# A change to a kernel

A Trainium2 kernel in Tile. Each change is traced through the code before it is run; then its result is given, and at the end why.

## The inputs

From the reference program:

~~~python
D_MODEL = 1024
BATCH = 1
SEQ = 512
DEPTH = 1
ATT_HEADS = 16
ATT_KV_HEADS = 2
ATT_HEAD_DIM = 64
WINDOW = 128
ATT_BLOCK = 128
SSD_EXPAND = 2
SSD_D_INNER = SSD_EXPAND * D_MODEL
SSD_HEAD_DIM = 64
SSD_HEADS = SSD_D_INNER // SSD_HEAD_DIM
SSD_GROUPS = 4
SSD_STATE = 128
SSD_CONV = 4
SSD_CHUNK = 128
FFN_HIDDEN = -(-8 * D_MODEL // (3 * 256)) * 256
LN_EPS = 1e-5
RMS_EPS = 1e-5
DEEPNORM_ALPHA = (2 * DEPTH) ** 0.25
DEEPNORM_BETA = (8 * DEPTH) ** -0.25
Q_DIM = ATT_HEADS * ATT_HEAD_DIM
KV_DIM = ATT_KV_HEADS * ATT_HEAD_DIM
BC_DIM = SSD_GROUPS * SSD_STATE
CONV_DIM = SSD_D_INNER + 2 * BC_DIM
IN_SIZES = (Q_DIM, KV_DIM, KV_DIM, SSD_D_INNER, SSD_D_INNER, BC_DIM, BC_DIM, SSD_HEADS, 2 * D_MODEL)
IN_DIM = sum(IN_SIZES)
kernel_name = 'hybrid_ssd_swa_sink_alibi_deepnorm'
~~~

The reference program's inputs, by name, type and shape:

~~~text
x: float32 [1, 512, 1024]
ln_in_g: float32 [1024]
ln_in_b: float32 [1024]
w_in: float32 [1, 1024, 8480]
conv_w: float32 [1, 4, 3072]
conv_b: float32 [1, 3072]
dt_bias: float32 [1, 32]
a_log: float32 [1, 32]
d_skip: float32 [1, 32]
ssd_norm_w: float32 [1, 2048]
att_sinks: float32 [1, 16]
w_ssd_out: float32 [1, 2048, 1024]
w_att_out: float32 [1, 1024, 1024]
w_mix_out: float32 [1, 1024, 1024]
ln_mix_g: float32 [1, 1024]
ln_mix_b: float32 [1, 1024]
w_ffn_gate: float32 [1, 1024, 2816]
w_ffn_up: float32 [1, 1024, 2816]
w_ffn_down: float32 [1, 2816, 1024]
ln_ffn_g: float32 [1, 1024]
ln_ffn_b: float32 [1, 1024]
~~~

## The kernel

This version passes the check below. Parts that the changes do not touch are left out, as marked.

~~~python
from contextlib import ExitStack
from functools import partial
import numpy as np
import concourse.bass as bass
import concourse.tile as tile
from concourse import mybir
from concourse.masks import make_identity
from concourse._compat import with_exitstack
F32 = mybir.dt.float32
F32R = mybir.dt.float32r
I32 = mybir.dt.int32
AF = mybir.ActivationFunctionType
ALU = mybir.AluOpType
AX = mybir.AxisListType
P = 128
S = 512
D = 1024
NT = S // P
KD = D // P
NQ = 8
NG = 4
NH = 32
NF = 22
EPS = 1e-5
ALPHA = 2.0 ** 0.25
BIG = 1e30
LAST = 7
RAW = 4
F_ATT = (2.0, 2.0, 0.5, 5.5, 1.0)
F_SSD = ((6.0, 6.0, 6.0), (6.0, 6.0, 6.0), (6.0, 6.0, 6.0), (5.0, 5.0, 5.0))
F_END = (12.0, 4.0, 8.0)
U_K, U_V, U_Q = 0, 1, 2
U_XBC = 10
U_Z = 34
U_GA = 50
U_GB = 58
U_YB = 66
U_YA = 74
U_MIX = 90
U_FG = 98
U_FU = 120
U_FD = 142
N_UNITS = 164
C_CW = 0
C_CB = 96
C_DS = 120
C_NW = 136
C_DTB = 152
C_LN = 153
N_COLS = 201
@with_exitstack
def kernel_body(
# ... lines 53 to 59 left out
    sinks: bass.AP,
    ln_in: bass.AP,
    ln_mix: bass.AP,
    ln_ffn: bass.AP,
    out: bass.AP,
):
    nc = tc.nc
    ctx.enter_context(tc.manual_schedule(engines={mybir.EngineType.PE}))
    PSUM = bass.MemoryType.PSUM
    def pool(name, bufs=1, **kw):
        return tc.tile_pool(name=name, bufs=bufs, reuse_waits="tile", **kw)
    def gap(pl, size):
        pl.tile([P, size // 4], F32, name="gap", tag=f"gap{size}")
    const = ctx.enter_context(pool("const"))
    wp = ctx.enter_context(pool("wp"))
    dram = ctx.enter_context(tc.tile_pool(name="dram", bufs=1, space=bass.MemoryType.DRAM))
    ident = const.tile([P, P], F32, name="ident")
    make_identity(nc, ident)
    tri = const.tile([P, P], F32, name="tri")
    nc.gpsimd.memset(tri, 1.0)
    nc.gpsimd.affine_select(
        out=tri, in_=tri, pattern=[[1, P]], compare_op=ALU.is_ge, fill=0.0,
        base=0, channel_multiplier=-1,
    )
    ones = const.tile([P, P], F32, name="ones")
    nc.gpsimd.memset(ones, 1.0)
    ones_r = const.tile([P, P], F32R, name="ones_r")
    nc.scalar.copy(out=ones_r, in_=ones)
    eps_t = const.tile([P, 1], F32, name="eps_t")
    nc.gpsimd.memset(eps_t, EPS)
    pc = const.tile([P, N_COLS], F32, name="pc")
    class Units:
        def __init__(self, order, ahead, slots):
            self.order, self.ahead, self.slots = order, ahead, slots
            self.raws, self.split, self.nload, self.nsplit, self.pos = {}, {}, 0, 0, 0
        def load(self, upto):
            while self.nload < min(upto, len(self.order)):
                w = wp.tile([P, D], F32, name="w_raw", tag="w_raw", bufs=RAW)
                nc.sync.dma_start(out=w, in_=wall[self.order[self.nload]])
                self.raws[self.nload] = w
                self.nload += 1
        def prepare(self, upto, eng=None, copy=None):
            while self.nsplit < min(upto, len(self.order)):
                self.load(self.nsplit + RAW)
                w = self.raws.pop(self.nsplit)
                slot = self.slots(self.nsplit, self.order[self.nsplit])
                if len(slot) == 2:
                    hi, lo = slot
                else:
                    pl, tag, bufs = slot
                    hi = pl.tile([P, D], F32R, name="w_hi", tag=tag + "h", bufs=bufs)
                    lo = pl.tile([P, D], F32R, name="w_lo", tag=tag + "l", bufs=bufs)
                (copy or nc.scalar.copy)(out=hi, in_=w)
                self.last = (eng or nc.vector).tensor_sub(out=lo, in0=w, in1=hi.bitcast(F32))
                self.split[self.nsplit] = (hi, lo)
                self.nsplit += 1
        def next(self, unit, kt=KD, ahead=None):
            assert self.order[self.pos] == unit, (self.pos, self.order[self.pos], unit)
            self.prepare(self.pos + (self.ahead if ahead is None else ahead))
            self.pos += 1
            return tuple(a.rearrange("p (k n) -> p k n", k=kt) for a in self.split.pop(self.pos - 1))
    def mm3(ps, lhs, rhs, start, stop):
        (lh, ll), (rh, rl) = lhs, rhs
        nc.tensor.matmul(ps, lh, rh, start=start, stop=False)
        nc.tensor.matmul(ps, lh, rl, start=False, stop=False)
        nc.tensor.matmul(ps, ll, rh, start=False, stop=stop)
    class Filler:
        def __init__(self):
            self.q, self.done, self.owed = [], set(), 0.0
        def add(self, name, gen):
            self.q.append((name, gen))
        def step(self):
            while self.q:
                name, gen = self.q[0]
                try:
                    next(gen)
                    return True
                except StopIteration:
                    self.q.pop(0)
                    self.done.add(name)
            return False
        def fill(self, us):
            self.owed += us / 0.65
            while self.owed >= 1.0 and self.step():
                self.owed -= 1.0
            self.owed = min(self.owed, 1.0)
        def need(self, name):
            while name not in self.done:
                if not self.step():
                    assert name in self.done, name
                self.owed -= 1.0
    def ln_stats(pl, src, between=None, cuts=(0, 512, 1024)):
        n = len(cuts) - 1
        st = pl.tile([P, 4, 6], F32, name="ln_st", tag="ln_st", bufs=2)[:, 0:n]
        for i in range(n):
            nc.vector.bn_stats(out=st[:, i], in_=src[:, cuts[i]:cuts[i + 1]])
            if i == 0 and between:
                between()
        mv = pl.tile([P, 2], F32, name="ln_mv", tag="ln_mv", bufs=3)
        nc.vector.bn_aggr(out=mv, in_=st)
        rs = pl.tile([P, 1], F32, name="ln_rs", tag="ln_rs", bufs=3)
        nc.scalar.activation(rs, mv[:, 1:2], AF.Sqrt, bias=eps_t, scale=1.0)
        return mv[:, 0:1], rs
    def normalize(src, mean, rs):
        nc.vector.tensor_scalar(
            out=src, in0=src, scalar1=mean, scalar2=rs, op0=ALU.subtract, op1=ALU.mult)
    def affine(src, dst, gb):
        first = nc.gpsimd.tensor_mul(dst, src, gb[:, 0])
        nc.gpsimd.tensor_add(dst, dst, gb[:, 1])
        return first
    def load_gb(gb, ap, eng=nc.sync):
        eng.dma_start(out=gb, in_=ap.unsqueeze(0).broadcast_to([P, 2, D]))
    def transposed_k(pp, f, srcs, k, ln, hi, lo, lo_eng, on_act=False, between=None):
        n = len(srcs) * P
        ps = pp.tile([P, n], F32, name="ps_tr", tag="ax")
        for i, t in enumerate(srcs):
            nc.tensor.transpose(ps[:, i * P:(i + 1) * P], t[:, k * P:(k + 1) * P], ident)
            if between:
                between(i)
        g = pc[:, C_LN + 16 * ln + k:C_LN + 16 * ln + k + 1]
        b = pc[:, C_LN + 16 * ln + 8 + k:C_LN + 16 * ln + 8 + k + 1]
        nc.scalar.activation(hi, ps, AF.Identity, bias=b, scale=g)
        if on_act:
            nc.scalar.activation(f, ps, AF.Identity, bias=b, scale=g)
        else:
            nc.vector.tensor_scalar(out=f, in0=ps, scalar1=g, scalar2=b, op0=ALU.mult, op1=ALU.add)
        return lo_eng.tensor_sub(out=lo, in0=f, in1=hi.bitcast(F32))
    def split_to(hi, lo, src):
        nc.scalar.copy(out=hi, in_=src)
        return nc.vector.tensor_sub(out=lo, in0=src, in1=hi.bitcast(F32))
    h_d = dram.tile([S, D], F32, name="h_d")
    a_d = dram.tile([P, P], F32, name="a_d")
    e_d = dram.tile([P, P], F32, name="e_d")
    def xbc(g):
        return [U_XBC + 16 + g, U_XBC + 20 + g] + [U_XBC + 4 * g + t for t in range(4)]
    x0 = xbc(0)
    order = [U_K, U_V, U_Q, U_Q + 1, U_Q + 2]
    for t in range(3, NQ):
        order += [x0.pop(0), U_Q + t]
    order += x0
    order += [U_GB + f for f in range(KD)]
    order += [U_YB + f for f in range(KD)]
    for g in range(NG):
        if g + 1 < NG:
            order += xbc(g + 1)
        order += [U_Z + 4 * g + t for t in range(4)]
# ... lines 206 to 208 left out
    units = Units(
        order, 3, lambda i, u: (kv_w[:, 2 * i], kv_w[:, 2 * i + 1]) if i < 2 else (wp, "w_", 3))
    p1 = ctx.enter_context(ExitStack())
    ph1 = p1.enter_context(pool("ph1"))
    psA = p1.enter_context(tc.tile_pool(name="psA", bufs=3, space=PSUM, reuse_waits="tile"))
    psX = p1.enter_context(tc.tile_pool(name="psX", bufs=5, space=PSUM, reuse_waits="tile"))
    hT_hi = ph1.tile([P, KD, S], F32R, name="hT_hi")
    hT_lo = ph1.tile([P, KD, S], F32R, name="hT_lo")
    filler = Filler()
    fill, need = filler.fill, filler.need
    def axt(shape, name):
        return psX.tile(shape, F32, name=name, tag="ax")
    def acc_tile(name):
        return psA.tile([P, S], F32, name=name, tag="mm")
    def product(unit, a_hi, a_lo, evac):
        ps = acc_tile("ps_mm")
        hi, lo = units.next(unit)
        for k in range(KD):
            mm3(ps, (hi[:, k], lo[:, k]), (a_hi[:, k], a_lo[:, k]), k == 0, k == KD - 1)
            if k == KD - 1:
                evac(ps)
            yield
    def cols(t):
        return t.rearrange("p (g j c t) -> p g j c t", g=NG, j=2, c=NT)
    dtv = const.tile([P, P], F32, name="dtv")
    dec = const.tile([P, P], F32, name="dec")
    cdec = const.tile([P, P], F32, name="cdec")
    nac = const.tile([P, P], F32, name="nac")
    gap(const, 32)
    def dt_chain(dtr, ps):
        nc.scalar.activation(dtr, ps[0:NH], AF.Identity, bias=pc[0:NH, C_DTB:C_DTB + 1], scale=1.0)
        nc.vector.tensor_add(dtr, dtr, ps[NH:2 * NH])
        yield
        w = ph1.tile([P, 9 * P], F32, name="dt_w", tag="tB")
        xd, ee, ss, s2, pl, dA, acT, eT, ea = (w[:, i * P:(i + 1) * P] for i in range(9))
        ea = ea[:, 0:NH]
        pst = axt([P, NT, NH], "ps_dtT")
        for c in range(NT):
            nc.tensor.transpose(pst[:, c], dtr[:, c * P:(c + 1) * P], ident[0:NH, 0:NH])
        xd5 = cols(xd)
        pst5 = pst.rearrange("p c (g t j) -> p g j c t", g=NG, t=4)
        for g in range(NG):
            nc.vector.tensor_copy(xd5[:, g], pst5[:, g])
        nc.vector.scalar_tensor_tensor(out=ee, in0=xd, scalar=-1.0, in1=xd, op0=ALU.mult, op1=ALU.min)
        first = nc.scalar.activation(ee, ee, AF.Exp)
        nc.vector.tensor_scalar_add(ss, ee, 2.0)
        nc.vector.reciprocal(ss, ss)
# ... lines 256 to 290 left out
    def g_xbc(g, i):
        if i < 2:
            unit_i = 16 + 4 * i + g
            dst = ph1.tile([P, S], F32, name="bc_f", tag="bc", bufs=4)
        else:
            unit_i = 4 * g + i - 2
            dst = ph1.tile([P, S], F32, name="xs_f", tag="xs", bufs=8)
        xbc_t[g, i] = dst
        def evac(ps):
            acc = ph1.tile([P, S], F32, name="cacc", tag="cacc", bufs=2) if g > 0 else dst
            cw = C_CW + 4 * unit_i
            nc.scalar.activation(
                acc, ps, AF.Identity, bias=pc[:, C_CB + unit_i:C_CB + unit_i + 1], scale=pc[:, cw + 3:cw + 4])
            for d in range(1, 4):
                nc.vector.scalar_tensor_tensor(
                    out=acc[:, d:], in0=ps[:, :S - d], scalar=pc[:, cw + 3 - d:cw + 4 - d],
                    in1=acc[:, d:], op0=ALU.mult, op1=ALU.add)
            if g > 0:
                nc.scalar.activation(dst, acc, AF.Silu)
        yield from product(U_XBC + unit_i, hT_hi, hT_lo, evac)
    at_stack = ExitStack()
    at = at_stack.enter_context(pool("att", side="right"))
    x_sb = at.tile([P, NT, D], F32, name="x_sb", tag="attT_lo")
    kv_w = at.tile([P, 4, D], F32R, name="kv_w", tag="attT_hi")
    wdt_sb = at.tile([P, KD, NH], F32, name="wdt_sb")
    wdt_r = at.tile([P, KD, P], F32R, name="wdt_r")
    wdt_hi, wdt_lo = wdt_r[:, :, 0:NH], wdt_r[:, :, NH:2 * NH]
    nc.gpsimd.memset(wdt_r[:, :, 2 * NH:].bitcast(F32), 0.0)
    kd = [at.tile([P, 2, S], F32R, name=f"kd{i}") for i in range(2)]
    v_sb = at.tile([P, NT, P], F32, name="v_sb")
    q_t = {}
    def evac_q(t, ps):
        q_t[t] = at.tile([P, 2, S], F32R, name="q_f", tag="q_f", bufs=2)
        for j in range(2):
            own, other = (slice(64 * h, 64 * h + 64) for h in (j, 1 - j))
            nc.scalar.mul(out=q_t[t][own, j], in_=ps[own], mul=0.125)
            nc.vector.scalar_tensor_tensor(
                out=q_t[t][other, j], in0=ps[own], scalar=0.125, in1=q_t[t][own, j].bitcast(F32),
                op0=ALU.mult, op1=ALU.subtract)
    def g_q(t):
        yield from product(U_Q + t, hT_hi, hT_lo, lambda ps: evac_q(t, ps))
    def g_gb(f):
        yield from product(
            U_GB + f, hT_hi, hT_lo, lambda ps: nc.scalar.copy(out=tB[:, f], in_=ps))
    def g_yb(f):
        yield from product(
            U_YB + f, attT_hi, attT_lo,
            lambda ps: nc.vector.tensor_tensor(out=tB[:, f], in0=tB[:, f], in1=ps, op=ALU.mult))
    def scores(t):
        kv, q = t // 4, q_t[t]
        bp = at.tile([P, 2, 2, P], F32, name="bp", tag="bp", bufs=2)
# ... lines 342 to 344 left out
        sc = at.tile([P, 2, NT, P], F32, name="sc", tag="sc", bufs=2)
# ... lines 346 to 351 left out
                    def keys(a):
                        return a.unsqueeze(1).broadcast_to([a.shape[0], 2, P]) if n == 0 else a
# ... lines 354 to 365 left out
        nm = at.tile([P, 2, NT], F32, name="nm", tag="nm", bufs=2)
# ... lines 367 to 370 left out
        es = at.tile([P, 2, NT], F32, name="es", tag="es", bufs=2)
# ... lines 372 to 374 left out
        sm = at.tile([P, 2, NT], F32, name="sm", tag="sm", bufs=2)
# ... lines 376 to 388 left out
    def weighted_values(t):
        kv, sc = t // 4, att_p.pop(t)
        pT = at.tile([P, 2, 7, P], F32, name="pT", tag="pT", bufs=1)
# ... lines 392 to 402 left out
        ps = axt([P, S], "ps_o")
# ... lines 404 to 421 left out
    rel_i = at.tile([P, 2, P], I32, name="rel_i")
    relm = at.tile([P, 2, P], F32, name="relm")
    beyond = at.tile([P, P], I32, name="beyond")
    def keep(a, past, fill):
        sign = 1 if past else -1
        nc.gpsimd.affine_select(
            out=a, in_=a, pattern=[[sign, P]], compare_op=ALU.is_ge, fill=fill, base=-int(past),
            channel_multiplier=-sign)
    nc.gpsimd.iota(rel_i, pattern=[[P, 2], [-1, P]], base=0, channel_multiplier=1)
    nc.gpsimd.tensor_copy(relm, rel_i)
    keep(relm[:, 0], False, 0.0)
    keep(relm[:, 1], True, 0.0)
    nc.gpsimd.tensor_add(relm[:, 1], relm[:, 1], relm[:, 0])
    keep(relm[:, 0], False, BIG)
    nc.gpsimd.memset(beyond.bitcast(F32), 1.0)
    keep(beyond.bitcast(F32), True, 0.0)
    for ti in range(NT):
        for o in range(2 if ti == 0 else 1):
            os = slice(o * 512, (o + 1) * 512) if ti == 0 else slice(0, D)
            nc.sync.dma_start(out=x_sb[:, ti, os], in_=x[ti * P:(ti + 1) * P, os])
    nc.sync.dma_start(out=wdt_sb, in_=wdt)
    nc.sync.dma_start(out=pc, in_=pcol)
    units.load(3)
    w = []
    ps_warm = acc_tile("ps_warm")[:, 0:P]
    ps = [axt([P, S], "ps_dt"), axt([P, S], "ps_k"), acc_tile("ps_v"), acc_tile("ps_q")]
    f_t = at.tile([P, 3, S], F32, name="f_t", tag="pT")
    x_t = [x_sb[:, ti] for ti in range(NT)]
    def warm_up(n):
        for _ in range(n):
            nc.tensor.transpose(ps_warm, ident, ident)
    def hT_tile(k, **kw):
        return transposed_k(psX, f_t[:, k % 3], x_t, k, 0, hT_hi[:, k], hT_lo[:, k], nc.vector, **kw)
    with tc.manual_schedule(engines={mybir.EngineType.DVE, mybir.EngineType.Activation}):
        nc.scalar.activation(at.tile([P, 1], F32, name="root"), eps_t, AF.Sqrt)
        warm_up(40)
        nmr = at.tile([P, NT + 1], F32, name="nmr")
        def row_scale(ti, mean, rs):
            nc.vector.reciprocal(rs, rs)
            nc.vector.scalar_tensor_tensor(
                out=nmr[:, ti:ti + 1], in0=mean, scalar=-1.0, in1=rs, op0=ALU.mult, op1=ALU.mult)
            nc.scalar.activation(x_t[ti], x_t[ti], AF.Identity, bias=nmr[:, ti:ti + 1], scale=rs)
        def act_stats(src):
            junk = f_t.rearrange("p a b -> p (a b)")[:, 0:D]
            mv = at.tile([P, 2], F32, name="ln_mv", tag="ln_mv", bufs=3)
            nc.scalar.activation(junk, src, AF.Identity, scale=1.0 / D, accum_out=mv[:, 0:1])
            nm = nmr[:, NT:NT + 1]
            nc.scalar.mul(out=nm, in_=mv[:, 0:1], mul=-1.0)
            nc.scalar.activation(junk, src, AF.Square, bias=nm, accum_out=mv[:, 1:2])
            rs = at.tile([P, 1], F32, name="ln_rs", tag="ln_rs", bufs=3)
            nc.scalar.activation(rs, mv[:, 1:2], AF.Sqrt, bias=eps_t, scale=1.0 / D)
            return mv[:, 0:1], rs
        row_scale(0, *ln_stats(at, x_t[0]))
        st1 = act_stats(x_t[1])
# ... lines 476 to 479 left out
        nc.vector.reciprocal(st3[1], st3[1])
        for a in (slice(0, 256), slice(256, D)):
            normalize(x_t[3][:, a], *st3)
        units.prepare(1)
        hT_tile(0, between=lambda i: warm_up(36 * (i == 0)))
        nc.scalar.copy(out=wdt_hi, in_=wdt_sb)
        nc.vector.tensor_sub(out=wdt_lo, in0=wdt_sb, in1=wdt_hi.bitcast(F32))
        units.prepare(2)
        hT_tile(1)
        units.prepare(3)
        w += [units.next(u, ahead=0) for u in (U_K, U_V, U_Q)]
        def part(k, o, a, b):
            nc.tensor.matmul(ps[o], w[o - 1][a][:, k], (hT_hi, hT_lo)[b][:, k],
                             start=k + a + b == 0, stop=k == KD - 1 and b == 1)
        def part_dt(k, b):
            nc.tensor.matmul(ps[0], wdt_r[:, k], (hT_hi, hT_lo)[b][:, k],
                             start=k + b == 0, stop=k == KD - 1 and b == 1)
        for o, a, b in ((1, 0, 0), (1, 1, 0), (2, 0, 0), (1, 0, 1), (2, 0, 1)):
            part(0, o, a, b)
        part_dt(0, 0)
        part_dt(0, 1)
        part(0, 2, 1, 0)
        for k in range(KD):
            if k > 0:
                for o in (1, 2):
                    for a in range(2):
                        part(k, o, a, 0)
                part_dt(k, 0)
                if k == 1:
                    part(0, 3, 0, 0)
                    part(0, 3, 0, 1)
                part(k, 3, 0, 0)
                part_dt(k, 1)
                for o in (1, 2):
                    part(k, o, 0, 1)
                if k == 1:
                    part(0, 3, 1, 0)
                part(k, 3, 1, 0)
                part(k, 3, 0, 1)
            if k + 2 < KD:
                dve_ins = hT_tile(k + 2)
            if k in (3, 5):
                units.prepare(4 + k // 5)
    for ti in range(NT):
        nc.gpsimd.dma_start(out=h_d[ti * P:(ti + 1) * P], in_=x_sb[:, ti])
    al_b = at.tile([P, NH], F32, name="al_b")
    snk = at.tile([P, 16], F32, name="snk")
    nsnk = at.tile([P, 16], F32, name="nsnk")
    gap(at, 320)
    nc.sync.dma_start(out=al_b, in_=a_log.unsqueeze(0).broadcast_to([P, NH]))
    nc.sync.dma_start(out=snk, in_=sinks.unsqueeze(0).broadcast_to([P, 16]))
    with tc.issue_after(dve_ins.ins):
        nc.vector.tensor_scalar_mul(nsnk, snk, -1.0)
    dtc = dt_chain(at.tile([NH, S], F32, name="dtr"), ps[0])
    next(dtc)
    def evac_k(kv):
        own = slice(64 * kv, 64 * kv + 64)
        for half in (own, slice(64 - 64 * kv, 128 - 64 * kv)):
            nc.scalar.copy(out=kd[kv][half, 0], in_=ps[1][own])
            nc.vector.tensor_sub(out=kd[kv][half, 1], in0=ps[1][own], in1=kd[kv][own, 0].bitcast(F32))
    evac_k(0)
    evac_q(0, ps[3])
    vT = at.tile([P, S], F32, name="vT", tag="pT")
    nc.scalar.copy(out=vT, in_=ps[2])
    evac_k(1)
    fill(2.6)
    psv = axt([P, NT, P], "ps_vt")
    for c in range(NT):
        nc.tensor.transpose(psv[:, c], vT[:, c * P:(c + 1) * P], ident)
    nc.vector.tensor_copy(v_sb, psv)
    fill(4.5)
    s0 = scores(0)
    next(s0)
    fill(2.5)
    next(s0)
    fill(6.0)
    tB = ph1.tile([P, KD, S], F32, name="tB", tag="tB")
    attT_hi = at.tile([P, NQ, S], F32R, name="attT_hi", tag="attT_hi")
    attT_lo = at.tile([P, NQ, S], F32R, name="attT_lo", tag="attT_lo")
    gap(at, 288)
    for t in range(NQ):
        if t + 1 < NQ:
            need(f"q{t + 1}")
            s1 = scores(t + 1)
            next(s1)
            fill(F_ATT[0])
            next(s1)
        else:
            s1 = None
            fill(F_ATT[0])
        fill(F_ATT[1])
        if t in (1, 3):
            next(dtc)
        wv = weighted_values(t)
        next(wv)
        fill(F_ATT[2])
        next(wv)
        fill(F_ATT[3])
        next(wv)
        fill(F_ATT[4])
    need("gb")
    while any(n == "gb" for n, _ in filler.q):
        filler.step()
    with tc.issue_after(last_exp[0].ins):
        for f in range(KD):
            nc.scalar.activation(tB[:, f], tB[:, f], AF.Sigmoid)
        for i in range(6):
            nc.scalar.activation(xbc_t[0, i], xbc_t[0, i], AF.Silu)
    for f in range(KD):
        filler.add("yb", g_yb(f))
    need("gb")
    while "yb" not in filler.done or any(n == "yb" for n, _ in filler.q):
        filler.step()
    at_stack.close()
    ya_stack = p1.enter_context(ExitStack())
    l2 = ya_stack.enter_context(pool("l2"))
    yacc = l2.tile([P, KD, S], F32, name="yacc")
    ssd_stack = ExitStack()
    sd = ssd_stack.enter_context(pool("ssd", side="right"))
    ar = a_d.rearrange("(g j c t) l -> g c j (t l)", g=NG, j=2, c=NT)
    er = e_d.rearrange("(g j c t) l -> g c j (t l)", g=NG, j=2, c=NT)
    dt5, dec5, cd5, nac5 = cols(dtv), cols(dec), cols(cdec), cols(nac)
    z_t, y_t, yn_t, L_t, E_t, a_t, h_t = {}, {}, {}, {}, {}, {}, {}
    def ssd_pre(i):
        g, c = divmod(i, NT)
        L = sd.tile([P, 2, 4, P], F32, name="L", tag="L", bufs=3)
        L_t[i] = L
        nc.sync.dma_start(
            out=L.rearrange("p j t l -> p j (t l)"),
            in_=ar[g, c].unsqueeze(0).broadcast_to([P, 2, 4 * P]))
        if c > 0:
            E = sd.tile([P, 4, P], F32, name="E", tag="E", bufs=2)
            E_t[i] = E
            for j in range(2):
                nc.sync.dma_start(
                    out=E[64 * j:64 * j + 64].rearrange("p t l -> p (t l)"),
                    in_=er[g, c, j].unsqueeze(0).broadcast_to([64, 4 * P]))
        Lf = L.rearrange("p j t l -> p (j t) l")
        nc.gpsimd.affine_select(
            out=Lf, in_=Lf, pattern=[[0, 8], [1, P]], compare_op=ALU.is_ge, fill=-BIG,
            base=0, channel_multiplier=-1)
        for j in range(2):
            for t in range(4):
                nc.scalar.activation(L[:, j, t], L[:, j, t], AF.Exp, bias=nac5[:, g, j, c, t:t + 1], scale=1.0)
    def ssd_a(i):
        g, c = divmod(i, NT)
        cs = slice(c * P, (c + 1) * P)
        b_f, c_f = xbc_t[g, 0], xbc_t[g, 1]
        xs = [xbc_t[g, 2 + t] for t in range(4)]
        if c == 0:
            y = sd.tile([P, 4, S], F32, name="y_g", tag="y_g", bufs=1)
# ... lines 631 to 633 left out
        L = L_t[i]
        ps = axt([P, P], "ps_cb")
        nc.tensor.matmul(ps, b_f[:, cs], c_f[:, cs], start=True, stop=True)
        cb = sd.tile([P, P], F32, name="cb", tag="cb", bufs=2)
        nc.scalar.copy(out=cb, in_=ps)
        Lf = L.rearrange("p j t l -> p (j t) l")
        nc.vector.tensor_tensor(out=Lf, in0=Lf, in1=cb.unsqueeze(1).broadcast_to([P, 8, P]), op=ALU.mult)
        ps = axt([P, 4, 2, 64], "ps_x")
        for t in range(4):
            nc.tensor.transpose(ps[:, t].rearrange("p j d -> p (j d)"), xs[t][:, cs], ident)
        X = sd.tile([P, 4, 2, 64], F32, name="X", tag="X", bufs=2)
        for j in range(2):
            nc.vector.tensor_tensor(
                out=X[:, :, j], in0=ps[:, :, j],
                in1=dt5[:, g, j, c].unsqueeze(2).broadcast_to([P, 4, 64]), op=ALU.mult)
        bt = Xd = None
        if c < NT - 1:
            ps = axt([P, P], "ps_bt")
            nc.tensor.transpose(ps, b_f[:, cs], ident)
            bt = sd.tile([P, P], F32, name="bt", tag="bt", bufs=2)
            nc.scalar.copy(out=bt, in_=ps)
            Xd = sd.tile([P, 4, 2, 64], F32, name="Xd", tag="Xd", bufs=2)
            for j in range(2):
                nc.gpsimd.tensor_tensor(
                    out=Xd[:, :, j], in0=X[:, :, j],
                    in1=dec5[:, g, j, c].unsqueeze(2).broadcast_to([P, 4, 64]), op=ALU.mult)
        a_t[i] = (X, bt, Xd)
    def ssd_b(i):
        g, c = divmod(i, NT)
        cs = slice(c * P, (c + 1) * P)
        y, c_f, L = y_t[g], xbc_t[g, 1], L_t.pop(i)
        X, bt, Xd = a_t.pop(i)
        h_prev = h_t.pop(g, None)
        if c < NT - 1:
            pss = axt([P, 4, 2, 64], "ps_st")
            nc.tensor.matmul(
                pss.rearrange("p t j d -> p (t j d)"), bt, Xd.rearrange("p t j d -> p (t j d)"),
                start=True, stop=True)
            h = sd.tile([P, 4, 2, 64], F32, name="h_st", tag="h_st", bufs=2)
            h_t[g] = h
            if c == 0:
                nc.scalar.copy(out=h, in_=pss)
            else:
                for j in range(2):
                    nc.gpsimd.tensor_tensor(
                        out=h[:, :, j], in0=h_prev[:, :, j],
                        in1=cd5[:, g, j, c].unsqueeze(2).broadcast_to([P, 4, 64]), op=ALU.mult)
                nc.vector.tensor_add(h, h, pss)
        if c > 0:
            pso = axt([P, 4, P], "ps_yo")
            for t in range(4):
                nc.tensor.matmul(
                    pso[:, t], h_prev[:, t].rearrange("p j d -> p (j d)"), c_f[:, cs], start=True, stop=True)
            yo = sd.tile([P, 4, P], F32, name="yo", tag="tmp", bufs=3)
            nc.vector.tensor_mul(yo, pso, E_t.pop(i))
            nc.gpsimd.tensor_add(y[:, :, cs], y[:, :, cs], yo)
        yield
        psd = axt([P, 4, P], "ps_yd")
        for t in range(4):
            for j in range(2):
                nc.tensor.matmul(
                    psd[64 * j:64 * j + 64, t], X[:, t, j], L[:, j, t], start=True, stop=True)
        nc.vector.tensor_add(y[:, :, cs], y[:, :, cs], psd)
        yield
    def g_z(g, t):
        def evac(ps):
            z = sd.tile([P, S], F32, name="z", tag="z", bufs=4)
            nc.scalar.activation(z, ps, AF.Silu)
            z_t[g, t] = z
        yield from product(U_Z + 4 * g + t, hT_hi, hT_lo, evac)
    def gate_norm(g):
        y = y_t[g]
        sq = sd.tile([P, S], F32, name="sq", tag="sq")
        for t in range(4):
# ... lines 708 to 710 left out
            else:
                s1 = sd.tile([P, S], F32, name="s1", tag="tmp", bufs=3)
                nc.scalar.square(out=s1, in_=y[:, t])
                nc.gpsimd.tensor_add(sq, sq, s1)
        sqr = [sd.tile([P, S], F32R, name="sqr", tag="tmp", bufs=3) for _ in range(2)]
        split_to(*sqr, sq)
        yield
        ps = axt([P, S], "ps_ms")
        for i in range(2):
            nc.tensor.matmul(ps, ones_r, sqr[i], start=i == 0, stop=i == 1)
        nc.scalar.activation(sq, ps, AF.Sqrt, bias=eps_t, scale=1.0 / 512.0)
        nc.vector.reciprocal(sq, sq)
        yield
        yh = l2.tile([P, 4, S], F32R, name="yh", tag="yh", bufs=1)
        yl = l2.tile([P, 4, S], F32R, name="yl", tag="yl", bufs=1)
        for t in range(4):
            i = 4 * g + t
            nc.vector.scalar_tensor_tensor(
                out=y[:, t], in0=y[:, t], scalar=pc[:, C_NW + i:C_NW + i + 1], in1=sq,
                op0=ALU.mult, op1=ALU.mult)
            split_to(yh[:, t], yl[:, t], y[:, t])
        yn_t[g] = (yh, yl)
        yield
    def g_ya(g, i, evac):
        ps = [acc_tile("ps_mm"), acc_tile("ps_mm")]
        hi, lo = units.next(U_YA + 4 * g + i, 4)
        yh, yl = yn_t[g]
        for u in range(2):
            us = slice(u * P, (u + 1) * P)
            if g == NG - 1 and i == u == 0:
                for a, b in ((hi, yh), (lo, yh), (hi, yl)):
                    for k in range(4):
                        nc.tensor.matmul(ps[u], a[:, k, us], b[:, k], start=a is hi and b is yh and k == 0,
                                         stop=b is yl and k == 3)
                evac(2 * i + u, ps[u])
                yield
                continue
            for k in range(4):
                mm3(ps[u], (hi[:, k, us], lo[:, k, us]), (yh[:, k], yl[:, k]), k == 0, k == 3)
                if k == 3:
                    evac(2 * i + u, ps[u])
                yield
    def evac_ya(g):
        def evac(f, ps):
            if g == 0:
                nc.scalar.copy(out=yacc[:, f], in_=ps)
            else:
                nc.vector.tensor_add(yacc[:, f], yacc[:, f], ps)
        return evac
    sga = {}
    def g_ga(f):
        def evac(ps):
            sga[f] = ph1.tile([P, S], F32, name="sga", tag="xs", bufs=8)
            nc.scalar.activation(sga[f], ps, AF.Sigmoid)
            nc.gpsimd.tensor_mul(yacc[:, f], yacc[:, f], sga[f])
            nc.gpsimd.tensor_add(yacc[:, f], yacc[:, f], tB[:, f])
        yield from product(U_GA + f, hT_hi, hT_lo, evac)
    def add_stage(g):
        if g + 1 < NG:
            for i in range(6):
                filler.add(f"x{g + 1}", g_xbc(g + 1, i))
        for t in range(4):
            filler.add(f"z{g}{t}", g_z(g, t))
        if g > 0:
            for i in range(4):
                filler.add(f"ya{g - 1}{i}", g_ya(g - 1, i, evac_ya(g - 1)))
        if g == NG - 1:
            for f in range(KD):
                filler.add(f"ga{f}", g_ga(f))
    def all_done(prefix):
        while any(str(n).startswith(prefix) for n, _ in filler.q):
            filler.step()
    ssd_pre(0)
    ssd_pre(1)
    ssd_a(0)
    fill(4.0)
    norm = iter(())
    for i in range(NG * NT):
        g, c = divmod(i, NT)
        if c == 0 and g > 0:
            norm = gate_norm(g - 1)
            next(norm)
        if c == 0:
            add_stage(g)
        f0, f1, f2 = F_SSD[g]
        if i + 2 < NG * NT:
            ssd_pre(i + 2)
        if i + 1 < NG * NT:
            if c == NT - 1:
                all_done(f"x{g + 1}")
            ssd_a(i + 1)
        fill(f0)
        b = ssd_b(i)
        next(b)
        go = c > 0 or g == NG - 1
        fill(f1)
        if go:
            next(norm, None)
        next(b)
        fill(f2)
        if go:
            next(norm, None)
        if c == NT - 1:
            all_done(f"z{g}")
            if g > 0:
                all_done(f"ya{g - 1}")
    norm = gate_norm(NG - 1)
    next(norm)
    fill(F_END[0])
    next(norm)
    fill(F_END[1])
    next(norm)
    fill(F_END[2])
    gap(sd, 480)
    ssd_stack.close()
    r3s = ExitStack()
    r3 = r3s.enter_context(pool("r3", side="right"))
    mT_hi = r3.tile([P, KD, S], F32R, name="mT_hi")
    mT_lo = r3.tile([P, KD, S], F32R, name="mT_lo")
    def evac_mix(f, ps):
        s = sga.pop(f)
        nc.vector.tensor_mul(s, s, ps)
        nc.vector.tensor_add(s, s, yacc[:, f])
        last_lo[0] = split_to(mT_hi[:, f], mT_lo[:, f], s)
    last_lo = [None]
    all_done("ga")
    for i in range(4):
        filler.add("e", g_ya(3, i, evac_mix))
    all_done("e")
    p1.close()
    order = [U_MIX + k for k in range(KD)] + [U_MIX, U_FG, U_FU, U_FG + 1, U_FU + 1]
    for f in range(2, NF):
        order += [U_FG + f, U_FU + f, U_FD + f - 2]
    order += [U_FD + NF - 2, U_FD, U_FD + NF - 1] + [U_FD + f for f in range(1, NF)]
    ph2 = ctx.enter_context(pool("ph2"))
    units = Units(
        order, 3,
        lambda i, u: (ph2, "wf_", 4) if 4 <= i < 8 or U_FG <= u < U_FD or 0 < len(order) - i - 3 <= 4
        else (wp, "w_", 3))
    h2 = ph2.tile([P, NT, D], F32, name="h2")
    h2T_hi = ph2.tile([P, KD, S], F32R, name="h2T_hi")
    h2T_lo = ph2.tile([P, KD, S], F32R, name="h2T_lo")
    psn = ctx.enter_context(ExitStack())
    psX = psn.enter_context(tc.tile_pool(name="psN", bufs=2, space=PSUM, side="right"))
    psm = ctx.enter_context(ExitStack())
    ps0 = psm.enter_context(tc.tile_pool(name="psM0", bufs=3, space=PSUM, reuse_waits="tile"))
    ps1 = psm.enter_context(tc.tile_pool(name="psM1", bufs=3, space=PSUM, reuse_waits="tile"))
    gb1 = ph2.tile([P, 2, D], F32, name="gb1", tag="ln_gb")
    load_gb(gb1, ln_in, nc.scalar)
    res = []
    for ti in range(NT):
        hr = r3.tile([P, D], F32, name="h_r", tag="h_r", bufs=4)
        nc.scalar.dma_start(out=hr, in_=h_d[ti * P:(ti + 1) * P])
        first = affine(hr, hr, gb1)
        if ti == 0:
            tc.add_manual_dep(
                first.ins, last_lo[0].ins.name,
                mybir.DependencyInfo(mybir.DependencyClass.Sync, mybir.DependencyReason.DATA), reason="ports")
        res.append(hr)
    gb2 = ph2.tile([P, 2, D], F32, name="gb2", tag="ln_gb")
    load_gb(gb2, ln_mix, nc.gpsimd)
    def h2T_tile(half, k, **kw):
        cs = slice(256 * half, 256 * half + 256)
        return transposed_k(
            psX, r3.tile([P, 256], F32, name="ln_f", tag="ln_f", bufs=3), [res[2 * half], res[2 * half + 1]], k, 1,
            h2T_hi[:, k, cs], h2T_lo[:, k, cs], nc.gpsimd, **kw)
    mix_w = []
    for half in range(2):
        toks = (2 * half, 2 * half + 1)
        acc = {}
        for ti in toks:
            acc[ti] = [pp.tile([P, S], F32, name="ps_mix", tag="mm")
                       for pp in ((ps1, ps1), (ps0, ps0), (ps1, ps0), (ps1, ps1))[ti]]
        for step in range(KD):
            if half == 0:
                mix_w.append(units.next(U_MIX + step, 2, ahead=min(3, KD - step)))
            elif step == KD - 1:
                mix_w[0] = units.next(U_MIX, 2, ahead=0)
            k = (4, 5, 6, 7, 1, 2, 3, 0)[step] if half else step
            hi, lo = mix_w[k]
            for ti in toks:
                ts = slice(ti * P, (ti + 1) * P)
                for o in range(2):
                    mm3(acc[ti][o], (mT_hi[:, k, ts], mT_lo[:, k, ts]), (hi[:, o], lo[:, o]),
                        step == 0, step == KD - 1)
            if half == 1:
                if step >= 4:
                    units.prepare(KD + 2 * step - 6)
                if 3 <= step < 7:
                    h2T_tile(0, 2 * (step - 3))
                    h2T_tile(0, 2 * (step - 3) + 1)
        for ti in toks:
            hr = res[ti]
            for o in range(2):
                os = slice(o * 512, (o + 1) * 512)
                nc.vector.scalar_tensor_tensor(
                    out=hr[:, os], in0=hr[:, os], scalar=ALPHA, in1=acc[ti][o], op0=ALU.mult, op1=ALU.add)
            mean, rs = ln_stats(r3, hr)
            nc.vector.reciprocal(rs, rs)
            normalize(hr, mean, rs)
    psm.close()
    psF = ctx.enter_context(tc.tile_pool(name="psF", bufs=4, space=PSUM, reuse_waits="tile"))
    def ff_product(ps, w, cs, between=None):
        hi, lo = w
        for k in range(KD):
            mm3(ps[:, cs], (hi[:, k], lo[:, k]), (h2T_hi[:, k, cs], h2T_lo[:, k, cs]), k == 0, k == KD - 1)
            if between:
                between(k)
    h2T_next = iter(range(KD))
    def second_half(k):
        nonlocal h2T_last
        if k % 2:
            h2T_last = h2T_tile(1, next(h2T_next))
    h2T_last = None
    first = []
    for i, u in enumerate((U_FG, U_FU, U_FG + 1, U_FU + 1)):
        first.append((psF.tile([P, S], F32, name="ps_ff", tag="mm"), units.next(u, ahead=4 - i)))
    for i, (ps, w) in enumerate(first):
        ff_product(ps, w, slice(0, 256), second_half if i > 1 else None)
    for ps, w in first:
        ff_product(ps, w, slice(256, 512))
    with tc.issue_after(h2T_last.ins):
        for ti in range(NT):
            affine(res[ti], h2[:, ti], gb2)
    psn.close()
    gap(r3, 96)
    r3s.close()
    psD = ctx.enter_context(tc.tile_pool(name="psD", bufs=4, space=PSUM, reuse_waits="tile"))
    r4 = ctx.enter_context(pool("r4", side="right"))
    hB_hi = r4.tile([P, NF, S // 2], F32R, name="hB_hi")
    hB_lo = r4.tile([P, NF, S // 2], F32R, name="hB_lo")
    gb3 = ph2.tile([P, 2, D], F32, name="gb3", tag="ln_gb")
    load_gb(gb3, ln_ffn)
    hA = {}
    def hidden(f, pg, pu):
        sg = r4.tile([P, S], F32, name="sgf", tag="sgf", bufs=2)
        nc.scalar.activation(sg, pg, AF.Silu)
        nc.vector.tensor_mul(sg, sg, pu)
        hA_hi = r4.tile([P, S // 2], F32R, name="hA_hi", tag="hA_hi", bufs=3)
        hA_lo = r4.tile([P, S // 2], F32R, name="hA_lo", tag="hA_lo", bufs=3)
        split_to(hA_hi, hA_lo, sg[:, 0:256])
        split_to(hB_hi[:, f], hB_lo[:, f], sg[:, 256:512])
        hA[f] = (hA_hi, hA_lo)
    def down(ps, hl, f, o, wd, end=NF):
        hi, lo = wd
        mm3(ps, hl, (hi[:, o], lo[:, o]), f == 0, f == end - 1)
    def cut(hl, i):
        return tuple(a[:, i * P:(i + 1) * P] for a in hl)
    def residual(ti, y, os, acc):
        nc.vector.scalar_tensor_tensor(
            out=y[:, os], in0=h2[:, ti, os], scalar=ALPHA, in1=acc, op0=ALU.mult, op1=ALU.add)
    def final(ti, acc=None, y=None, cuts=(0, 512, 1024)):
        if acc:
            y = r4.tile([P, D], F32, name="y_o", tag="y_o", bufs=2)
# ... lines 965 to 975 left out
    accA = [[psD.tile([P, S], F32, name="ps_da", tag="dn") for _ in range(2)] for _ in range(2)]
    def down_a(f):
        wd = units.next(U_FD + f, 2)
        hl = hA.pop(f)
        for i in range(2):
            for o in range(2):
                down(accA[i][o], cut(hl, i), f, o, wd)
    def down_b(f):
        wd = units.next(U_FD + f, 2)
        for i in range(2):
            for o in range(2):
                down(accB[i][o], cut((hB_hi[:, f], hB_lo[:, f]), i), f, o, wd, NF - LAST if i + o == 2 else NF)
    hidden(0, first[0][0], first[1][0])
    hidden(1, first[2][0], first[3][0])
    for f in range(2, NF):
        pss = []
        for u in (U_FG, U_FU):
            ps = psF.tile([P, S], F32, name="ps_ff", tag="mm")
# ... lines 994 to 998 left out
    accB = [[psF.tile([P, S], F32, name="ps_db", tag="mm") for _ in range(2)] for _ in range(2)]
# ... lines 1000 to 1006 left out
    y3 = r4.tile([P, D], F32, name="y_o", tag="y_o", bufs=2)
# ... lines 1008 to 1014 left out
    for cs in (slice(0, 256), slice(256, 512)):
        ps = psD.tile([P, 256], F32, name="ps_end", tag="dn")
# ... lines 1017 to 1022 left out
_INS = ['x', 'wall', 'wdt', 'pcol', 'a_log', 'sinks', 'ln_in', 'ln_mix', 'ln_ffn']
_OUTS = [((512, 1024), 'float32')]
def _layout(inp):
    a = {k: np.asarray(v) for k, v in inp.items()}
    w_in = a['w_in'][0]
    def tiles(w, k):
        n = 1024 // k
        kk = w.shape[0] // P
        return w.reshape(kk // k, k, P, w.shape[1] // n, n).transpose(0, 3, 2, 1, 4).reshape(-1, P, 1024)
# ... lines 1032 to 1046 left out
    dtb = np.tile(a['dt_bias'][0], 4).reshape(P, 1)
# ... lines 1048 to 1056 left out
def kernel(**inputs):
# ... lines 1058 to 1065 left out
    for name in _INS:
        a = _np.ascontiguousarray(laid[name])
        arrays[f"in_{name}_dram"] = a
        args.append(nc.dram_tensor(f"in_{name}_dram", a.shape, _mybir.dt.from_np(a.dtype), kind="ExternalInput").ap())
    for i, (shape, dtype) in enumerate(_OUTS):
        dt = _mybir.dt.from_np(_np.dtype(dtype))
        args.append(nc.dram_tensor(f"out_{i}_dram", shape, dt, kind="ExternalOutput").ap())
# ... lines 1073 to 1078 left out
~~~

## The check

Each version is built for the chip and then run in the instruction-level simulator with its race detector on. The run must end, and the outputs must be finite and agree with the reference within bounds. A version can fail by a data race, a semaphore race, a deadlock, NaN or inf, wrong values, a read of memory that it has not written, or a refusal by the build. The simulator fills memory that was never written with NaN and refuses most reads of bytes that still belong to an earlier tile. Tile gives a tile its slot at its first write; tiles of one tag take their slots in the order in which the code first writes them, while other ready work may be reordered; a deadlock over slots is found when the kernel is built. The race detector takes semaphore waits and drains, with what follows from them, as order. Queue order serves between TensorE's matmuls and transposes, except in the row-tile case below; on another engine it does not order a compute instruction's write after an earlier compute instruction's read, whatever the distance. It also counts as data races, when nothing orders them, two engines on one PSUM bank and 32-partition quadrant, reads included; two matmuls from different row tiles of one tiling mode into one bank and quadrant; and two Pool instructions in which different Q7 cores both read or both write the same 16 partitions, the cores being counted from each operand's start partition. A wait on an engine's compute instruction covers its earlier compute instructions. Most reads of SBUF or PSUM bytes last written under another tensor's name are refused, padding included.

## Change 1, to the kernel above

~~~diff
--- before.py
+++ after.py
@@ -28,7 +28,7 @@
 RAW = 4
 F_ATT = (2.0, 2.0, 0.5, 5.5, 1.0)
 F_SSD = ((6.0, 6.0, 6.0), (6.0, 6.0, 6.0), (6.0, 6.0, 6.0), (5.0, 5.0, 5.0))
-F_END = (12.0, 4.0, 8.0)
+F_END = (7.5, 16.5)
 U_K, U_V, U_Q = 0, 1, 2
 U_XBC = 10
 U_Z = 34
@@ -164,11 +164,10 @@
         nc.vector.tensor_scalar(
             out=src, in0=src, scalar1=mean, scalar2=rs, op0=ALU.subtract, op1=ALU.mult)
     def affine(src, dst, gb):
-        first = nc.gpsimd.tensor_mul(dst, src, gb[:, 0])
+        nc.gpsimd.tensor_mul(dst, src, gb[:, 0])
         nc.gpsimd.tensor_add(dst, dst, gb[:, 1])
-        return first
-    def load_gb(gb, ap, eng=nc.sync):
-        eng.dma_start(out=gb, in_=ap.unsqueeze(0).broadcast_to([P, 2, D]))
+    def load_gb(gb, ap):
+        nc.sync.dma_start(out=gb, in_=ap.unsqueeze(0).broadcast_to([P, 2, D]))
     def transposed_k(pp, f, srcs, k, ln, hi, lo, lo_eng, on_act=False, between=None):
         n = len(srcs) * P
         ps = pp.tile([P, n], F32, name="ps_tr", tag="ax")
@@ -186,7 +185,8 @@
         return lo_eng.tensor_sub(out=lo, in0=f, in1=hi.bitcast(F32))
     def split_to(hi, lo, src):
         nc.scalar.copy(out=hi, in_=src)
-        return nc.vector.tensor_sub(out=lo, in0=src, in1=hi.bitcast(F32))
+        nc.vector.tensor_sub(out=lo, in0=src, in1=hi.bitcast(F32))
+    x_d = dram.tile([S, D], F32, name="x_d")
     h_d = dram.tile([S, D], F32, name="h_d")
     a_d = dram.tile([P, P], F32, name="a_d")
     e_d = dram.tile([P, P], F32, name="e_d")
@@ -496,6 +496,7 @@
                              start=k + b == 0, stop=k == KD - 1 and b == 1)
         for o, a, b in ((1, 0, 0), (1, 1, 0), (2, 0, 0), (1, 0, 1), (2, 0, 1)):
             part(0, o, a, b)
+            warm_up(3 * (b == 0))
         part_dt(0, 0)
         part_dt(0, 1)
         part(0, 2, 1, 0)
@@ -521,7 +522,7 @@
             if k in (3, 5):
                 units.prepare(4 + k // 5)
     for ti in range(NT):
-        nc.gpsimd.dma_start(out=h_d[ti * P:(ti + 1) * P], in_=x_sb[:, ti])
+        nc.gpsimd.dma_start(out=x_d[ti * P:(ti + 1) * P], in_=x_sb[:, ti])
     al_b = at.tile([P, NH], F32, name="al_b")
     snk = at.tile([P, 16], F32, name="snk")
     nsnk = at.tile([P, 16], F32, name="nsnk")
@@ -577,6 +578,16 @@
         fill(F_ATT[3])
         next(wv)
         fill(F_ATT[4])
+    gb1 = [at.tile([P, D], F32, name="gb1", tag="q_f", bufs=2) for _ in range(2)]
+    for i, t in enumerate(gb1):
+        nc.gpsimd.dma_start(out=t, in_=ln_in[i:i + 1].broadcast_to([P, D]))
+    for ti in range(NT):
+        row = at.tile([P, D], F32, name="row", tag="sc", bufs=2)
+        rows = slice(ti * P, (ti + 1) * P)
+        nc.gpsimd.dma_start(out=row, in_=x_d[rows])
+        nc.gpsimd.tensor_mul(row, row, gb1[0])
+        nc.gpsimd.tensor_add(row, row, gb1[1])
+        nc.gpsimd.dma_start(out=h_d[rows], in_=row)
     need("gb")
     while any(n == "gb" for n, _ in filler.q):
         filler.step()
@@ -729,6 +740,8 @@
                 out=y[:, t], in0=y[:, t], scalar=pc[:, C_NW + i:C_NW + i + 1], in1=sq,
                 op0=ALU.mult, op1=ALU.mult)
             split_to(yh[:, t], yl[:, t], y[:, t])
+            if t == 1:
+                yield
         yn_t[g] = (yh, yl)
         yield
     def g_ya(g, i, evac):
@@ -738,10 +751,11 @@
         for u in range(2):
             us = slice(u * P, (u + 1) * P)
             if g == NG - 1 and i == u == 0:
-                for a, b in ((hi, yh), (lo, yh), (hi, yl)):
-                    for k in range(4):
-                        nc.tensor.matmul(ps[u], a[:, k, us], b[:, k], start=a is hi and b is yh and k == 0,
-                                         stop=b is yl and k == 3)
+                for k in range(4):
+                    nc.tensor.matmul(ps[u], hi[:, k, us], yh[:, k], start=k == 0, stop=False)
+                    nc.tensor.matmul(ps[u], lo[:, k, us], yh[:, k], start=False, stop=False)
+                for k in range(4):
+                    nc.tensor.matmul(ps[u], hi[:, k, us], yl[:, k], start=False, stop=k == 3)
                 evac(2 * i + u, ps[u])
                 yield
                 continue
@@ -802,13 +816,13 @@
         fill(f0)
         b = ssd_b(i)
         next(b)
-        go = c > 0 or g == NG - 1
+        slots = (0, 1, 1) if g == NG - 1 else (2, 3, 4)
         fill(f1)
-        if go:
+        for _ in range(slots.count(2 * c)):
             next(norm, None)
         next(b)
         fill(f2)
-        if go:
+        for _ in range(slots.count(2 * c + 1)):
             next(norm, None)
         if c == NT - 1:
             all_done(f"z{g}")
@@ -818,9 +832,9 @@
     next(norm)
     fill(F_END[0])
     next(norm)
+    next(norm)
+    next(norm)
     fill(F_END[1])
-    next(norm)
-    fill(F_END[2])
     gap(sd, 480)
     ssd_stack.close()
     r3s = ExitStack()
@@ -831,8 +845,7 @@
         s = sga.pop(f)
         nc.vector.tensor_mul(s, s, ps)
         nc.vector.tensor_add(s, s, yacc[:, f])
-        last_lo[0] = split_to(mT_hi[:, f], mT_lo[:, f], s)
-    last_lo = [None]
+        split_to(mT_hi[:, f], mT_lo[:, f], s)
     all_done("ga")
     for i in range(4):
         filler.add("e", g_ya(3, i, evac_mix))
@@ -855,20 +868,13 @@
     psm = ctx.enter_context(ExitStack())
     ps0 = psm.enter_context(tc.tile_pool(name="psM0", bufs=3, space=PSUM, reuse_waits="tile"))
     ps1 = psm.enter_context(tc.tile_pool(name="psM1", bufs=3, space=PSUM, reuse_waits="tile"))
-    gb1 = ph2.tile([P, 2, D], F32, name="gb1", tag="ln_gb")
-    load_gb(gb1, ln_in, nc.scalar)
     res = []
     for ti in range(NT):
         hr = r3.tile([P, D], F32, name="h_r", tag="h_r", bufs=4)
         nc.scalar.dma_start(out=hr, in_=h_d[ti * P:(ti + 1) * P])
-        first = affine(hr, hr, gb1)
-        if ti == 0:
-            tc.add_manual_dep(
-                first.ins, last_lo[0].ins.name,
-                mybir.DependencyInfo(mybir.DependencyClass.Sync, mybir.DependencyReason.DATA), reason="ports")
         res.append(hr)
     gb2 = ph2.tile([P, 2, D], F32, name="gb2", tag="ln_gb")
-    load_gb(gb2, ln_mix, nc.gpsimd)
+    load_gb(gb2, ln_mix)
     def h2T_tile(half, k, **kw):
         cs = slice(256 * half, 256 * half + 256)
         return transposed_k(
~~~

### Trace

1. Hunks, in the diff's order.
- `F_END` becomes two numbers.
- `affine`, `load_gb` and `split_to` lose return values and the engine argument.
- `x_d`, a DRAM tile [512, 1024], is added.
- `warm_up(3 * (b == 0))` adds PE transposes into `ps_warm`.
- The normalised x is stored to `x_d` instead of `h_d`.
- After the attention loop, `gb1` (two tiles, tag "q_f") and `row` (tag "sc") compute the affine on Pool and store to `h_d`.
- `gate_norm` gets a yield at `t == 1`.
- The first `g_ya(3, 0)` product is reordered.
- `slots` replaces `go`, and the tail calls are rearranged.
- `last_lo`, the old `gb1` in "ln_gb", its affine and the manual dependency go.
- `gb2` loads on sync.

2. Names. Does a removed value still have a user? `first.ins` and `last_lo[0]` were used only in the removed block. `h2T_last` comes from `transposed_k`, whose return stays, and the later `first = []` is its own list. `load_gb(gb3, ln_ffn)` passes two arguments. `F_END[2]` is gone, and indices 0 and 1 exist.

3. Warm-up. The loop tuples are (1,0,0), (1,1,0), (2,0,0), (1,0,1), (2,0,1), so three have b = 0, which gives nine transposes. Do they clear bits of an open group? `ps_warm`, `ps_v` and `ps_q` are the three "mm" tiles of `psA` with `bufs=3`; `ps_dt` and `ps_k` are in `psX`. Each [P, 512] fp32 tile is 2 KiB, one bank. The Trainium skill's PSUM page limits a `first_mm` clear to the bank written, so `ps[1]` and `ps[2]` keep their bits. Could the longer life of `ps_warm` starve a slot? It would need a fourth "mm" tile before the loop's end, and the next is in `product`, which starts after this block. All writers are TensorE, in queue order. Closed.

4. Sizes of the reused tags. "q_f" was [P, 2, 512] F32R = 4096 bytes, and `gb1[i]` is [P, 1024] F32 = 4096 bytes. "sc" was [P, 2, 4, 128] = 4096 bytes, and `row` is 4096 bytes. `bufs=2` matches in both. The pool does not grow.

5. Who writes what is read? `gb1[0]` takes `ln_in[0:1]` broadcast to [128, 1024] and `gb1[1]` takes `ln_in[1:2]`. The old load broadcast `ln_in` to [P, 2, D], so its rows 0 and 1 are the scale and the shift. `row` for ti = 0 takes x_d[0:128], for ti = 3 x_d[384:512]. The store loop fills all four row blocks of `x_d` from `x_sb[:, ti]`. Then `row*gb1[0] + gb1[1]` goes to `h_d[rows]`, and all 512 rows are written. Both DRAM buffers are Tile tiles, so the DMA read after write receives a semaphore; the DMA page warns that one queue gives no such order, and here order does not rest on the queue. Pool operands are all SBUF, legal. All start at partition 0 over 128 partitions, so each Q7 core keeps its own 16.

6. Slots at that place. Can the Pool DMAs wait for ever? `gb1` needs the "q_f" slots of q_t[6] and q_t[7], whose readers lie in `scores(6)` and `scores(7)`, partly left out; both generators are traced before the new lines. The first `row` tiles need "sc" from t = 6 and 7, taken in `weighted_values`, also traced earlier. The third `row` needs the first one's store to `h_d`, which waits only for the Pool add. No PE instruction consumes `row` or `gb1`. No cycle. `at_stack.close()` follows, and the `ssd` tiles over those bytes wait for the releases; this can delay but not close a loop, because the row work needs nothing from the ssd phase.

7. `gate_norm` yields: one after `split_to(*sqr, sq)`, two after the reciprocal, three at t = 1, four after `yn_t[g]` is set. For g = 1 and 2, `slots = (2, 3, 4)`. The initial `next` gives yield one. At c = 1, count(2) gives yield two and count(3) yield three. At c = 2, count(4) after `fill(f1)` gives yield four. Could the filler reach `g_ya(g - 1)` before `yn_t[g - 1]` exists, a KeyError in the build?

8. Count. Each product yields 8 times. Ahead of ya stand 6 xbc and 4 z products, 80 steps, and the 81st step opens `g_ya`. Fills until the fourth yield: 3 at c = 0, 3 at c = 1, 2 at c = 2, eight of 6.0/0.65 = 9.23, which is 73.8, plus at most 1.0 owed: 74 steps. `all_done(f"x{g + 1}")` runs only at c = 3. So 74 is below 80. For g = 3 there are only 4 z products, 32 steps; `slots = (0, 1, 1)` sets `yn_t[2]` after three fills of 5.0/0.65 = 7.69, 23.1 plus 1 = 24 steps. Below 32. For g = 0, `norm` is `iter(())` and `next(norm, None)` returns None.

9. Deadlock over `y_g`, `bufs=1`. y of stage g takes its slot in `ssd_a(4g)`, whose init lines are left out, and must await the last reads of y(g-1) in `gate_norm(g-1)`. Meanwhile `ps_yd` tiles of stage g hold "ax" slots of 5. Does the later split hold PE? The only PE work in `gate_norm` is `ps_ms`, still at c = 1 after `fill(f1)` for g = 1 and 2 and at c = 0 for g = 3, the same places as under `go`. Past it only ACT and DVE work remains, which these engines, free in schedule here, can do before the stage's y additions. "tmp": two `sqr`, then `yo` of c = 1, then `yo` of c = 2 reusing a slot freed by `ps_ms`, which is earlier on PE. `yh` and `yl`, `bufs=1`, need `ya(g-2)` finished, ensured by `all_done(f"ya{g - 1}")` at the preceding stage's end. Closed.

10. Tail. `next`, `fill(7.5)`, then three `next` reach yield four, so `yn_t[3]` exists before `g_ya(3, i, evac_mix)` is added. The queue holds only ga products there. They take "xs" slots of 8, and the ssd readers of the old tiles are all traced before; `all_done("ga")` finishes them.

11. `g_ya(3, 0)` at u = 0: `start` only at k = 0 of hi·yh; 8 matmuls hi·yh and lo·yh, then 4 of hi·yl with stop at k = 3. These are the same 12 products, one group, one bank. Rounding order alone differs.

12. Mix phase. `hr` loads `h_d[rows]`, already affine, and then `ALPHA*hr + acc` uses it. The affine is applied exactly once, as before. The manual dependency concerned "ports", and data order comes from tile accesses. `gb2` is the first tile of "ln_gb" now; `gb3` awaits its release by `affine(res[ti], h2[:, ti], gb2)`. The 8192-byte slot is unchanged. The sync queue may stall on `gb2` until phase-1 bytes are free, but their users' weights were loaded for the earlier `units`, ahead of it.

13. Weighing. No fault is found. The riskiest new accesses are the `row` tiles in "sc" with the `h_d` round trip, closed by `nc.gpsimd.dma_start(out=h_d[rows], in_=row)` covering all rows with tracked DRAM tiles; next comes the 74-against-80 step margin before `yn_t`. Left-out lines in `scores` and `weighted_values` leave a small doubt. The forecast is a pass.

Verdict before the run: it passes the check (chance of passing: 88 in 100).

### Result

The version passed the check. It also gave the right result on a Trainium2 chip.

## Why change 1 passed

A near version read memory that it had not written, or went out of bounds:

~~~text
RuntimeError: Attempt to read data for sbuf tensor yh_3346 (id: 374) accessed memory that's potentially conflicting with
  - attT_lo_641 (line 559, id: 81)
~~~

From that version to this one:

~~~diff
--- before.py
+++ after.py
@@ -735,5 +735,4 @@
         yh = l2.tile([P, 4, S], F32R, name="yh", tag="yh", bufs=1)
         yl = l2.tile([P, 4, S], F32R, name="yl", tag="yl", bufs=1)
-        yn_t[g] = (yh, yl)
         for t in range(4):
             i = 4 * g + t
@@ -744,4 +743,5 @@
             if t == 1:
                 yield
+        yn_t[g] = (yh, yl)
         yield
     def g_ya(g, i, evac):
@@ -817,11 +817,11 @@
         b = ssd_b(i)
         next(b)
-        slots = (0, 1, 2, 3) if g == NG - 1 else (2, 4, 5, 6)
+        slots = (0, 1, 1) if g == NG - 1 else (2, 3, 4)
         fill(f1)
-        if 2 * c in slots:
+        for _ in range(slots.count(2 * c)):
             next(norm, None)
         next(b)
         fill(f2)
-        if 2 * c + 1 in slots:
+        for _ in range(slots.count(2 * c + 1)):
             next(norm, None)
         if c == NT - 1:
~~~

The easiest place to break is the hand-over of `yh` and `yl` from `gate_norm` to the queued `g_ya`. The tiles are filled in two parts around the new `if t == 1: yield`, and `g_ya` reads all four k.

The near version set `yn_t[g] = (yh, yl)` before the loop and used `slots` (2, 4, 5, 6) for g below 3. Its third yield came in c = 2 after `fill(f1)` and its fourth only after the next `fill(f2)`. By then nine fills of 6.0/0.65 = 9.23 give at least 83 steps. Six xbc and four z products take 80, so step 83 is k = 2 of the first `g_ya`, whose `yh[:, 2]` had no traced write. The message, a read of `yh_3346` over bytes of `attT_lo_641`, fits this. Stage 1 is likely, since it uses the first `yh`. The (0, 1, 2, 3) of g = 3 had the same flaw: five fills of 7.69 make 38 steps, past 32 z steps.

Now `yn_t[g]` follows the loop, and `slots` reaches the fourth yield after eight fills (at most 74 steps of 80), or three at g = 3 (at most 24 of 32). The code's trace order decides: a read traced before its write has no write to wait for. An early lookup of `yn_t` would now stop the build with a KeyError instead (not run).

The trace in hindsight. The forecast was right. Step 8 decided it: 74 against 80 and 24 against 32 both recount, and step 7 places the yields correctly. The trace framed the danger as a KeyError, which is correct for this version; the near run shows the other form, a half-filled `yh`. Step 13 ranked the `row` and `h_d` round trip above this margin, while the near run broke at the margin. Step 6 rested partly on left-out lines of `scores` and `weighted_values`, and step 9 on the left-out init of `y_g`; the pass settles the slot questions there for the build and simulator. The separate chip run gave the right result.

To carry over. When a producer generator is split by another yield, count the consumer's filler steps up to each yield, and check that the tile is published only after its last part is written and before the first consumer step.
